# Reordering the depthwise-convolution pipeline of the pw1 phase: Scalar and Vector step order, the PE/Vector tap split, and when the two partial sums are joined

A Trainium2 kernel in raw Bass, reviewed for correctness before it was run.

## The reference

~~~python
import jax, jax.numpy as jnp
from jax import lax
import numpy as np
D_MODEL = 1024
BATCH = 1
SEQ = 512
DEPTH = 2
N_MIXERS = 2
N_A_LAYERS = (DEPTH + 1) // 2
N_B_LAYERS = DEPTH // 2
CONV_KERNEL = 31
POOL_WINDOWS = (2, 4, 8, 16)
N_POOL_GROUPS = len(POOL_WINDOWS)
POOL_GROUP_DIM = D_MODEL // N_POOL_GROUPS
D_FF = ((8 * D_MODEL // 3 + 127) // 128) * 128
FFN_CONV_KERNEL = 3
RMS_EPS = 1e-6
LN_EPS = 1e-5
kernel_name = "hybrid_conformerconv_msnpool_convffn"
def rmsnorm(x, g):
    xf = x.astype(jnp.float32)
    y = xf * lax.rsqrt(jnp.mean(xf * xf, axis=-1, keepdims=True) + RMS_EPS)
    return (y * g.astype(jnp.float32)).astype(x.dtype)
def layernorm(x, g, b):
    xf = x.astype(jnp.float32)
    mu = jnp.mean(xf, axis=-1, keepdims=True)
    var = jnp.mean(jnp.square(xf - mu), axis=-1, keepdims=True)
    y = (xf - mu) * lax.rsqrt(var + LN_EPS)
    return (y * g.astype(jnp.float32) + b.astype(jnp.float32)).astype(x.dtype)
def causal_dwconv(x, w, b):
    k, c = w.shape
    y = lax.conv_general_dilated(
        x, w[:, None, :].astype(x.dtype),
        window_strides=(1,), padding=((k - 1, 0),),
        dimension_numbers=("NWC", "WIO", "NWC"),
        feature_group_count=c)
    return y + b
def conformer_conv_module(h, w_pw1, b_pw1, w_dw, b_dw, ln_g, ln_b, w_pw2, b_pw2):
    d = h.shape[-1]
    a = jnp.einsum("bsd,de->bse", h, w_pw1) + b_pw1
    u = a[..., :d] * jax.nn.sigmoid(a[..., d:])
    u = causal_dwconv(u, w_dw, b_dw)
    u = jax.nn.silu(layernorm(u, ln_g, ln_b))
    return jnp.einsum("bsd,de->bse", u, w_pw2) + b_pw2
def multiscale_pool_mixer(h, w_grp, b_grp, scale):
    bsz, s, d = h.shape
    hf = h.astype(jnp.float32)
    cs = jnp.concatenate(
        [jnp.zeros((bsz, 1, d), jnp.float32), lax.cumsum(hf, axis=1)], axis=1)
    t = jnp.arange(s)
    outs = []
    for g, w in enumerate(POOL_WINDOWS):
        sl = slice(g * POOL_GROUP_DIM, (g + 1) * POOL_GROUP_DIM)
        c = cs[..., sl]
        lagged = jnp.pad(c[:, : s + 1 - w], ((0, 0), (w - 1, 0), (0, 0)))
        win_sum = c[:, 1:] - lagged
        cnt = jnp.minimum(t + 1, w).astype(jnp.float32)[None, :, None]
        outs.append(win_sum / cnt - hf[..., sl])
    pooled = jnp.stack(outs, axis=2).astype(h.dtype)
    mixed = jnp.einsum("bsgc,gce->bsge", pooled, w_grp).reshape(bsz, s, d)
    return scale * (mixed + b_grp)
def conv_ffn(h, w_up, w_dw, b_dw, w_down):
    up = jnp.einsum("bsd,df->bsf", h, w_up)
    act, gate = up[..., :D_FF], up[..., D_FF:]
    act = causal_dwconv(act, w_dw, b_dw)
    return jnp.einsum("bsf,fd->bsd", jax.nn.silu(act) * gate, w_down)
def setup_inputs(seed: int = 0) -> dict:
    key = jax.random.key(seed)
    ks = jax.random.split(key, 24)
    f32 = jnp.float32
    D, G, Cg = D_MODEL, N_POOL_GROUPS, POOL_GROUP_DIM
    nrm = lambda k, shape, sc: jax.random.normal(k, shape, f32) * sc
    gain = lambda k, shape: 1.0 + 0.05 * jax.random.normal(k, shape, f32)
    return {
        "x": jax.random.normal(ks[0], (BATCH, SEQ, D), f32),
        "norm_mix": gain(ks[1], (DEPTH, D)),
        "norm_ffn": gain(ks[2], (DEPTH, D)),
        "conv_w_pw1": nrm(ks[3], (N_A_LAYERS, D, 2 * D), D ** -0.5),
        "conv_b_pw1": nrm(ks[4], (N_A_LAYERS, 2 * D), 0.02),
        "conv_w_dw": nrm(ks[5], (N_A_LAYERS, CONV_KERNEL, D), CONV_KERNEL ** -0.5),
        "conv_b_dw": nrm(ks[6], (N_A_LAYERS, D), 0.02),
        "conv_ln_g": gain(ks[7], (N_A_LAYERS, D)),
        "conv_ln_b": nrm(ks[8], (N_A_LAYERS, D), 0.02),
        "conv_w_pw2": nrm(ks[9], (N_A_LAYERS, D, D), D ** -0.5),
        "conv_b_pw2": nrm(ks[10], (N_A_LAYERS, D), 0.02),
        "pool_w": nrm(ks[11], (N_B_LAYERS, G, Cg, Cg), Cg ** -0.5),
        "pool_b": nrm(ks[12], (N_B_LAYERS, D), 0.02),
        "pool_scale": gain(ks[13], (N_B_LAYERS, D)),
        "ffn_w_up": nrm(ks[14], (DEPTH, D, 2 * D_FF), D ** -0.5),
        "ffn_w_dw": nrm(ks[15], (DEPTH, FFN_CONV_KERNEL, D_FF), FFN_CONV_KERNEL ** -0.5),
        "ffn_b_dw": nrm(ks[16], (DEPTH, D_FF), 0.02),
        "ffn_w_down": nrm(ks[17], (DEPTH, D_FF, D), D_FF ** -0.5),
        "final_norm": gain(ks[18], (D,)),
    }
def reference(x, norm_mix, norm_ffn, conv_w_pw1, conv_b_pw1, conv_w_dw, conv_b_dw,
              conv_ln_g, conv_ln_b, conv_w_pw2, conv_b_pw2, pool_w, pool_b, pool_scale,
              ffn_w_up, ffn_w_dw, ffn_b_dw, ffn_w_down, final_norm):
    ia, ib = 0, 0
    for i in range(DEPTH):
        h = rmsnorm(x, norm_mix[i])
        if i % N_MIXERS == 0:
            x = x + conformer_conv_module(
                h, conv_w_pw1[ia], conv_b_pw1[ia], conv_w_dw[ia], conv_b_dw[ia],
                conv_ln_g[ia], conv_ln_b[ia], conv_w_pw2[ia], conv_b_pw2[ia])
            ia += 1
        else:
            x = x + multiscale_pool_mixer(h, pool_w[ib], pool_b[ib], pool_scale[ib])
            ib += 1
        h = rmsnorm(x, norm_ffn[i])
        x = x + conv_ffn(h, ffn_w_up[i], ffn_w_dw[i], ffn_b_dw[i], ffn_w_down[i])
    return rmsnorm(x, final_norm)
_drawn_inputs = setup_inputs
def setup_inputs(seed=0):
    import zlib
    import numpy as np
    out = dict(_drawn_inputs(seed))
    spreads = {}
    factors = {'conv_b_pw1': 4.253,
     'conv_ln_b': 5.035,
     'conv_b_pw2': 3.193,
     'pool_b': 4.289,
     'ffn_b_dw': 4.644}
    for name, (base, spread) in spreads.items():
        noise = np.random.default_rng([zlib.crc32(name.encode()), seed]).standard_normal(out[name].shape)
        drawn = base * np.exp(spread * noise) if base else spread * noise
        out[name] = __import__('jax').numpy.asarray(drawn.astype(out[name].dtype))
    for name, factor in factors.items():
        out[name] = (out[name] * factor).astype(out[name].dtype)
    return out
~~~

## The kernel before

This version passed the check below.

~~~python
import concourse.bass as bass
from concourse import mybir
from contextlib import ExitStack
P = 128
D = 1024
T = 512
FF = 2816
KD = D // P
KF = FF // P
UNIT = 8 * 2 * P
DOWN_K = KF // 2
DOWN_UNIT = DOWN_K * P
POOL_UNIT = 2 * 2 * 2 * P
TAPS = 31
PAD = TAPS - 1
WINDOWS = (2, 4, 8, 16)
RMS_EPS = 1e-6
LN_EPS = 1e-5
DEPTH = 2
PW1_STEPS = 4
PW2_STEPS = 2
UP_STEPS = KF // 2
DOWN_STEPS = KD
M_PW1 = 0
M_PW2 = M_PW1 + PW1_STEPS
M_UP = [M_PW2 + PW2_STEPS, 0]
M_DOWN = [M_UP[0] + UP_STEPS, 0]
M_POOL = M_DOWN[0] + DOWN_STEPS
M_UP[1] = M_POOL + 1
M_DOWN[1] = M_UP[1] + UP_STEPS
DRAINED_PW1, DRAINED_UP, DRAINED_POOL = 0, (PW1_STEPS, PW1_STEPS + UP_STEPS + 2), PW1_STEPS + UP_STEPS
X_PW2, X_DOWN, X_POOL = 0, (KD, 3 * KD), 2 * KD
H_IN, H_PW2, H_POOL = 0, KD, 2 * KD
Q_IN, Q_PW2, Q_DOWN, Q_POOL = 0, KD, (2 * KD, 4 * KD), 3 * KD
S_IN, S_PW2, S_DOWN, S_POOL = 0, KD + 1, (2 * (KD + 1), 4 * (KD + 1)), 3 * (KD + 1)
COL = {}
_at = 0
for _name, _n in [("mix0", KD), ("mix1", KD), ("ffn0", KD), ("ffn1", KD), ("final", KD), ("b_pw1", 2 * KD),
                  ("b_dw", KD), ("ln_g", KD), ("ln_b", KD), ("b_pw2", KD), ("pool_b", KD), ("pool_s", KD),
                  ("w_dw", KD * TAPS), ("ffn_dw", DEPTH * KF * 4)]:
    COL[_name] = _at
    _at += _n
N_COLS = _at
PE_TAPS = [11, 12, 12, 14]
DIAG_TAPS = [max(PE_TAPS[0::2]), max(PE_TAPS[1::2])]
EARLY_TAPS = 18
BANK_SUM, BANK_CONV, BANK_MEAN = 4, 5, 7
def build(nc, x_in, vecs, ident_in, w_pw1, w_pw2, w_up, w_down, w_pool, out):
    f32, f32r = mybir.dt.float32, mybir.dt.float32r
    ALU, ACT = mybir.AluOpType, mybir.ActivationFunctionType
    MUL, ADD, SUB = ALU.mult, ALU.add, ALU.subtract
    ctx = ExitStack()
    with ctx:
        at = [nc.sbuf_base]
        def place(name, shape, dt, offset=None):
            size = 4
            for n in shape[1:]:
                size *= n
            size = (size + 31) // 32 * 32
            if offset is None:
                offset = at[0]
                at[0] += size
            return nc.alloc_sbuf_tensor_at(name, shape, dt, offset=offset)
        at[0] = (at[0] + 31) // 32 * 32
        par = place("par", [P, N_COLS], f32)
        ident = place("ident", [P, P], f32)
        ones = place("ones", [P, P], f32)
        eps = place("eps", [P, 2], f32)
        inv_count = place("inv_count", [P, 16], f32)
        x_res = place("x_res", [P, KD, T], f32)
        h_hi = place("h_hi", [P, KD, T], f32r)
        h_lo = place("h_lo", [P, KD, T], f32r)
        w_raw = [place(f"w_raw{s}", [P, UNIT], f32) for s in range(2)]
        w_hi = [place(f"w_hi{s}", [P, UNIT], f32r) for s in range(2)]
        w_lo = [place(f"w_lo{s}", [P, UNIT], f32r) for s in range(2)]
        rms = place("rms", [P, T], f32)
        sumsq = place("sumsq", [P, T], f32)
        sq = place("sq", [P, 2, T], f32)
        act_in = place("act_in", [P, 2, 2 + T], f32)
        y = place("y", [P, 2, T], f32)
        U_HI = at[0]
        u_hi = place("u_hi", [P, KF, T], f32r)
        U_LO = at[0]
        u_lo = place("u_lo", [P, KF, T], f32r)
        v_hi, v_lo = u_lo[:, 0:KD, :], u_lo[:, KD:2 * KD, :]
        conv_out = place("conv_out", [P, KD, T], f32, U_HI)
        o = U_HI + KD * T * 4
        glu = place("glu", [P, 2, PAD + T], f32, o)
        glu_hi = place("glu_hi", [P, 2, PAD + T], f32r, o + 4352)
        glu_lo = place("glu_lo", [P, 2, PAD + T], f32r, o + 2 * 4352)
        tap_sum = place("tap_sum", [P, 2, T], f32, o + 3 * 4352)
        val, gate = y, act_in[:, :, 2:2 + T]
        o_taps = o + 3 * 4352 + 4096
        tap_hi = place("tap_hi", [P, KD * TAPS], f32r, o_taps)
        tap_lo = place("tap_lo", [P, KD * TAPS], f32r, o_taps + 1024)
        o_diag = [o_taps + 2048, o_taps + 2048 + 4 * DIAG_TAPS[0] * P * 4]
        diag_hi = [[place(f"diag_hi{q}{t}", [P, DIAG_TAPS[q], P], f32r, o_diag[q] + t * DIAG_TAPS[q] * P * 4)
                    for t in range(2)] for q in range(2)]
        diag_lo = [[place(f"diag_lo{q}{t}", [P, DIAG_TAPS[q], P], f32r, o_diag[q] + (2 + t) * DIAG_TAPS[q] * P * 4)
                    for t in range(2)] for q in range(2)]
        assert o_diag[1] + 4 * DIAG_TAPS[1] * P * 4 <= U_HI + 2 * KF * T * 4
        mean = place("mean", [P, T], f32, o)
        rstd = place("rstd", [P, T], f32, o + 2048)
        pool_h = place("pool_h", [P, 2, 16 + T], f32, U_HI)
        win_a = place("win_a", [P, 2, 16 + T], f32, U_HI + 4224)
        win_b = place("win_b", [P, 2, 16 + T], f32, U_HI + 2 * 4224)
        pooled = place("pooled", [P, 2, T], f32, U_HI + 3 * 4224)
        out_sb = place("out_sb", [P, KD, T], f32, U_HI)
        bank = [ctx.enter_context(nc.psum_tensor(f"bank{b}", [P, T], f32)) for b in range(8)]
        def sem(name):
            return ctx.enter_context(nc.semaphore(name))
        def sems(name, n=2):
            return [sem(f"{name}{i}") for i in range(n)]
        par_loaded, ident_loaded, out_stored = sem("par_loaded"), sem("ident_loaded"), sem("out_stored")
        x_loaded = sems("x_loaded", 4)
        raw_loaded = sems("raw_loaded")
        w_rounded = sems("w_rounded")
        w_split = sems("w_split")
        unit_done = sems("unit_done")
        drained = sems("drained", 4)
        x_updated, h_rounded, h_split = sem("x_updated"), sem("h_rounded"), sem("h_split")
        squared, summed = sem("squared"), sem("summed")
        stat_mm, root_done, rms_ready = sem("stat_mm"), sem("root_done"), sem("rms_ready")
        consts_set, memory_cleared = sem("consts_set"), sem("memory_cleared")
        taps_split, tap_rounded = sem("taps_split"), sem("tap_rounded")
        diag_ready = sems("diag_ready")
        gate_ready, glu_done = sems("gate_ready"), sems("glu_done")
        glu_rounded, glu_split = sems("glu_rounded"), sems("glu_split")
        tap_step = sems("tap_step")
        conv_mm, conv_drained = sems("conv_mm"), sem("conv_drained")
        mean_mm, mean_ready, centred = sem("mean_mm"), sem("mean_ready"), sem("centred")
        dev_squared, dev_summed = sem("dev_squared"), sem("dev_summed")
        std_ready, rstd_ready = sem("std_ready"), sem("rstd_ready")
        normed, swished, v_rounded, v_split = sem("normed"), sem("swished"), sem("v_rounded"), sem("v_split")
        tap2_done, tap1_done, conv3_done = sems("tap2_done"), sems("tap1_done"), sems("conv3_done")
        silu_done, act_scaled = sems("silu_done"), sems("act_scaled")
        u_rounded, u_split = sems("u_rounded"), sems("u_split")
        pool_step, pooled_done = sem("pool_step"), sem("pooled_done")
        out_ready = sem("out_ready")
        def col(name, i, n=1):
            return par[:, bass.ds(COL[name] + i, n)]
        def flat(ap):
            return ap.rearrange("p a t -> p (a t)")
        def chunk(tensor, c):
            return flat(tensor[:, bass.ds(c, 1), :])
        def as_f32(ap):
            return ap.bitcast(f32)
        block = ctx.enter_context(nc.Block())
        @block.sync
        def _(sp):
            sp.dma_start(par[:, :], vecs).then_inc(par_loaded, 16)
            sp.dma_start(x_res[:, 0:2, :], x_in[:, 0:2, :]).then_inc(x_loaded[0], 16)
            def load_step(source, first, m, columns, wait=True):
                for s in range(2):
                    if wait:
                        sp.wait_ge(w_split[s], m)
                    sp.dma_start(w_raw[s][:, 0:columns], source[first + s]).then_inc(raw_loaded[s], 16)
            load_step(w_pw1, 0, M_PW1, UNIT, wait=False)
            for q in range(1, 4):
                sp.dma_start(x_res[:, 2 * q:2 * q + 2, :], x_in[:, 2 * q:2 * q + 2, :]).then_inc(x_loaded[q], 16)
            sp.dma_start(ident[:, :], ident_in).then_inc(ident_loaded, 16)
            with sp.Fori(1, PW1_STEPS) as i:
                load_step(w_pw1, 2 * i, M_PW1 + i, UNIT)
            with sp.Fori(0, PW2_STEPS) as i:
                load_step(w_pw2, 2 * i, M_PW2 + i, UNIT)
            for layer in range(DEPTH):
                if layer == 1:
                    load_step(w_pool, 0, M_POOL, POOL_UNIT)
                with sp.Fori(0, UP_STEPS) as i:
                    load_step(w_up, 2 * i + 2 * UP_STEPS * layer, M_UP[layer] + i, UNIT)
                with sp.Fori(0, DOWN_STEPS) as e:
                    load_step(w_down, 2 * e + 2 * DOWN_STEPS * layer, M_DOWN[layer] + e, DOWN_UNIT)
            for c in range(KD):
                sp.wait_ge(out_ready, c + 1)
                sp.dma_start(out[:, c, :], out_sb[:, c, :]).then_inc(out_stored, 16)
            sp.wait_ge(out_stored, 16 * KD)
        @block.gpsimd
        def _(pool):
            nc.gpsimd.memset(ones[:, :], 1.0).then_inc(consts_set, 1)
            nc.gpsimd.memset(eps[:, 0:1], RMS_EPS).then_inc(consts_set, 1)
            nc.gpsimd.memset(eps[:, 1:2], LN_EPS).then_inc(consts_set, 1)
            nc.gpsimd.memset(act_in[:, :, 0:2], 0.0).then_inc(consts_set, 1)
            nc.gpsimd.memset(glu[:, :, 0:PAD], 0.0).then_inc(consts_set, 1)
            for t in range(max(WINDOWS) - 1):
                nc.gpsimd.memset(inv_count[:, t:t + 1], 1.0 / (t + 1)).then_inc(consts_set, 1)
        CONSTS = 5 + max(WINDOWS) - 1
        @block.scalar
        def _(act):
            def round_unit(s, m, columns, first=False):
                act.wait_ge(raw_loaded[s], 16 * (m + 1))
                if not first:
                    act.wait_ge(unit_done[s], m)
                nc.scalar.activation(w_hi[s][:, 0:columns], w_raw[s][:, 0:columns], ACT.Copy).then_inc(w_rounded[s], 1)
            def round_x(c, norm, s_index, t):
                if norm is not None:
                    nc.scalar.activation(chunk(h_hi, c), chunk(x_res, c), ACT.Copy, scale=col(norm, c)).then_inc(h_rounded, 1)
                act.wait_ge(summed, s_index)
                nc.scalar.activation(sq[:, t, :], chunk(x_res, c), ACT.Square).then_inc(squared, 1)
            def root(n):
                act.wait_ge(stat_mm, n + 1)
                nc.scalar.activation(rms[:, :], bank[BANK_SUM][:, :], ACT.Sqrt, scale=1.0 / D, bias=eps[:, 0:1]).then_inc(root_done, 1)
            act.wait_ge(par_loaded, 16)
            act.wait_ge(consts_set, CONSTS)
            for c in range(KD):
                act.wait_ge(x_loaded[c // 2], 16)
                round_x(c, "mix0", S_IN + max(c, 1), c % 2)
                if c == 1:
                    for s in range(2):
                        round_unit(s, M_PW1, UNIT, first=True)
                if c == 5:
                    nc.scalar.activation(tap_hi[:, :], par[:, COL["w_dw"]:COL["w_dw"] + KD * TAPS], ACT.Copy).then_inc(tap_rounded, 1)
            root(0)
            def diagonals(i, t):
                if i == 0 and t == 0:
                    act.wait_ge(ident_loaded, 16)
                    act.wait_ge(taps_split, 1)
                if i >= 2:
                    act.wait_ge(conv_mm[t], i - 1)
                for k in range(PE_TAPS[i]):
                    w = (2 * i + t) * TAPS + k
                    nc.scalar.activation(diag_hi[i % 2][t][:, k, :], ident[:, :], ACT.Copy, scale=as_f32(tap_hi[:, w:w + 1])).then_inc(diag_ready[t], 1)
                    nc.scalar.activation(diag_lo[i % 2][t][:, k, :], ident[:, :], ACT.Copy, scale=as_f32(tap_lo[:, w:w + 1])).then_inc(diag_ready[t], 1)
            diagonals(0, 0)
            diagonals(0, 1)
            for i in range(PW1_STEPS):
                round_unit(0, M_PW1 + i + 1, UNIT)
                for t in range(2):
                    act.wait_ge(drained[2 + t], DRAINED_PW1 + i + 1)
                    nc.scalar.activation(gate[:, t, :], gate[:, t, :], ACT.Sigmoid, bias=col("b_pw1", KD + 2 * i + t)).then_inc(gate_ready[t], 1)
                round_unit(1, M_PW1 + i + 1, UNIT)
                for t in range(2):
                    act.wait_ge(glu_done[t], i + 1)
                    if i:
                        act.wait_ge(conv_mm[t], i)
                    nc.scalar.activation(glu_hi[:, t, :], glu[:, t, :], ACT.Copy).then_inc(glu_rounded[t], 1)
                if i < PW1_STEPS - 1:
                    diagonals(i + 1, 0)
                    diagonals(i + 1, 1)
            act.wait_ge(mean_mm, 1)
            nc.scalar.activation(mean[:, :], bank[BANK_MEAN][:, :], ACT.Copy, scale=1.0 / D).then_inc(mean_ready, 1)
            for c in range(KD):
                act.wait_ge(centred, c + 1)
                if c >= 2:
                    act.wait_ge(dev_summed, c - 1)
                nc.scalar.activation(sq[:, c % 2, :], conv_out[:, c, :], ACT.Square).then_inc(dev_squared, 1)
            act.wait_ge(dev_summed, KD)
            nc.scalar.activation(rstd[:, :], bank[BANK_SUM][:, :], ACT.Sqrt, scale=1.0 / D, bias=eps[:, 1:2]).then_inc(std_ready, 1)
            for c in range(KD):
                act.wait_ge(normed, c + 1)
                nc.scalar.activation(conv_out[:, c, :], conv_out[:, c, :], ACT.Silu, scale=col("ln_g", c), bias=col("ln_b", c)).then_inc(swished, 1)
                act.wait_ge(swished, c + 1)
                nc.scalar.activation(v_hi[:, c, :], conv_out[:, c, :], ACT.Copy).then_inc(v_rounded, 1)
            def pw2_step(j, next_m):
                for s in range(2):
                    for t in range(2):
                        c = 4 * j + 2 * s + t
                        act.wait_ge(x_updated, X_PW2 + c + 1)
                        round_x(c, "ffn0", S_PW2 + c, t)
                    round_unit(s, next_m, UNIT)
            for j in range(PW2_STEPS):
                pw2_step(j, M_PW2 + j + 1)
            def up_step(layer, i, columns):
                m, f = M_UP[layer], DRAINED_UP[layer]
                n = layer * UP_STEPS
                for t in range(2):
                    act.wait_ge(drained[t], f + i + 1)
                    w = COL["ffn_dw"] + 4 * (layer * KF + t) + 8 * i
                    nc.scalar.activation(y[:, t, :], act_in[:, t, 2:2 + T], ACT.Identity,
                                         scale=par[:, bass.ds(w + 2, 1)], bias=par[:, bass.ds(w + 3, 1)]).then_inc(tap2_done[t], 1)
                round_unit(0, m + i + 1, columns)
                for t in range(2):
                    act.wait_ge(conv3_done[t], n + i + 1)
                    nc.scalar.activation(y[:, t, :], y[:, t, :], ACT.Silu).then_inc(silu_done[t], 1)
                for t in range(2):
                    act.wait_ge(drained[2 + t], f + i + 1)
                    nc.scalar.activation(chunk(u_hi, 2 * i + t), y[:, t, :], ACT.Copy).then_inc(u_rounded[t], 1)
                round_unit(1, m + i + 1, columns)
            def down_step(layer, j, columns):
                m = M_DOWN[layer]
                for t in range(2):
                    round_unit(0, m + 2 * j + t + 1, columns[t])
                    act.wait_ge(x_updated, X_DOWN[layer] + 2 * j + t + 1)
                    round_x(2 * j + t, None, S_DOWN[layer] + 2 * j + t, t)
                    round_unit(1, m + 2 * j + t + 1, columns[t])
            for layer in range(DEPTH):
                if layer == 1:
                    root(2)
                    for c in range(KD):
                        act.wait_ge(pooled_done, c + 1)
                        nc.scalar.activation(v_hi[:, c, :], pooled[:, c % 2, :], ACT.Copy).then_inc(v_rounded, 1)
                    for s in range(2):
                        for e in range(4 * s, 4 * s + 4):
                            act.wait_ge(x_updated, X_POOL + e + 1)
                            round_x(e, "ffn1", S_POOL + e, e % 2)
                        round_unit(s, M_UP[1], UNIT)
                root(1 if layer == 0 else 3)
                with act.Fori(0, UP_STEPS - 1) as i:
                    up_step(layer, i, UNIT)
                up_step(layer, UP_STEPS - 1, DOWN_UNIT)
                with act.Fori(0, DOWN_STEPS // 2 - 1) as j:
                    down_step(layer, j, (DOWN_UNIT, DOWN_UNIT))
                j = DOWN_STEPS // 2 - 1
                if layer == 0:
                    down_step(layer, j, (DOWN_UNIT, POOL_UNIT))
                else:
                    m = M_DOWN[1] + 2 * j + 1
                    for t in range(2):
                        if t == 0:
                            round_unit(0, m, DOWN_UNIT)
                        act.wait_ge(x_updated, X_DOWN[1] + 2 * j + t + 1)
                        round_x(2 * j + t, None, S_DOWN[1] + 2 * j + t, t)
                        if t == 0:
                            round_unit(1, m, DOWN_UNIT)
            root(4)
        @block.vector
        def _(dve):
            V = nc.vector
            def split_unit(s, m, columns):
                dve.wait_ge(w_rounded[s], m + 1)
                V.tensor_tensor(w_lo[s][:, 0:columns], w_raw[s][:, 0:columns], as_f32(w_hi[s][:, 0:columns]), SUB).then_inc(w_split[s], 1)
            def clear_sums():
                V.memset(sumsq[:, :], 0.0).then_inc(summed, 1)
            def split_x(c, norm, h_index, q_index, s_index, t):
                if norm is not None:
                    dve.wait_ge(h_rounded, h_index + 1)
                    V.scalar_tensor_tensor(chunk(h_lo, c), chunk(x_res, c), col(norm, c), as_f32(chunk(h_hi, c)), MUL, SUB).then_inc(h_split, 1)
                dve.wait_ge(squared, q_index + 1)
                dve.wait_ge(summed, s_index + 1)
                V.tensor_tensor(sumsq[:, :], sumsq[:, :], sq[:, t, :], ADD).then_inc(summed, 1)
            def inverse(n):
                dve.wait_ge(root_done, n + 1)
                V.reciprocal(rms[:, :], rms[:, :]).then_inc(rms_ready, 1)
                dve.wait_ge(rms_ready, n + 1)
            clear_sums()
            dve.wait_ge(par_loaded, 16)
            for c in range(KD):
                dve.wait_ge(x_loaded[c // 2], 16)
                split_x(c, "mix0", H_IN + c, Q_IN + c, S_IN + c, c % 2)
                if c == 1:
                    for s in range(2):
                        split_unit(s, M_PW1, UNIT)
                if c == 5:
                    dve.wait_ge(tap_rounded, 1)
                    V.tensor_tensor(tap_lo[:, :], par[:, COL["w_dw"]:COL["w_dw"] + KD * TAPS], as_f32(tap_hi[:, :]), SUB).then_inc(taps_split, 1)
            inverse(0)
            dve.wait_ge(consts_set, CONSTS)
            steps_before = [sum(TAPS - n for n in PE_TAPS[:i]) for i in range(PW1_STEPS)]
            def taps(i, first=0, last=TAPS):
                for k in range(max(first, PE_TAPS[i]), last):
                    for t in range(2):
                        c = 2 * i + t
                        src, w = glu[:, t, k:k + T], col("w_dw", c * TAPS + k)
                        if k == PE_TAPS[i]:
                            V.tensor_scalar(tap_sum[:, t, :], src, w, col("b_dw", c), MUL, ADD).then_inc(tap_step[t], 1)
                        else:
                            dve.wait_ge(tap_step[t], steps_before[i] + k - PE_TAPS[i])
                            V.scalar_tensor_tensor(tap_sum[:, t, :], src, w, tap_sum[:, t, :], MUL, ADD).then_inc(tap_step[t], 1)
            def conv_sum(i):
                for t in range(2):
                    dve.wait_ge(tap_step[t], steps_before[i] + TAPS - PE_TAPS[i])
                    dve.wait_ge(conv_mm[t], i + 1)
                    V.tensor_tensor(conv_out[:, 2 * i + t, :], bank[BANK_CONV + t][:, :], tap_sum[:, t, :], ADD).then_inc(conv_drained, 1)
            for i in range(PW1_STEPS):
                for t in range(2):
                    dve.wait_ge(unit_done[0], M_PW1 + i + 1)
                    V.tensor_tensor(val[:, t, :], bank[t][:, :], rms[:, :], MUL).then_inc(drained[t], 1)
                split_unit(0, M_PW1 + i + 1, UNIT)
                if i:
                    taps(i - 1, last=EARLY_TAPS)
                for t in range(2):
                    dve.wait_ge(unit_done[1], M_PW1 + i + 1)
                    V.tensor_tensor(gate[:, t, :], bank[2 + t][:, :], rms[:, :], MUL).then_inc(drained[2 + t], 1)
                split_unit(1, M_PW1 + i + 1, UNIT)
                if i:
                    taps(i - 1, first=EARLY_TAPS)
                    conv_sum(i - 1)
                for t in range(2):
                    dve.wait_ge(gate_ready[t], i + 1)
                    dve.wait_ge(drained[t], DRAINED_PW1 + i + 1)
                    V.scalar_tensor_tensor(glu[:, t, PAD:PAD + T], val[:, t, :], col("b_pw1", 2 * i + t), gate[:, t, :], ADD, MUL).then_inc(glu_done[t], 1)
                for t in range(2):
                    dve.wait_ge(glu_rounded[t], i + 1)
                    V.tensor_tensor(glu_lo[:, t, :], glu[:, t, :], as_f32(glu_hi[:, t, :]), SUB).then_inc(glu_split[t], 1)
            taps(PW1_STEPS - 1)
            conv_sum(PW1_STEPS - 1)
            dve.wait_ge(mean_ready, 1)
            for c in range(KD):
                V.tensor_tensor(conv_out[:, c, :], conv_out[:, c, :], mean[:, :], SUB).then_inc(centred, 1)
            clear_sums()
            dve.wait_ge(std_ready, 1)
            V.reciprocal(rstd[:, :], rstd[:, :]).then_inc(rstd_ready, 1)
            dve.wait_ge(rstd_ready, 1)
            def split_v(c):
                dve.wait_ge(v_rounded, c + 1)
                V.tensor_tensor(v_lo[:, c, :], conv_out[:, c, :], as_f32(v_hi[:, c, :]), SUB).then_inc(v_split, 1)
            for c in range(KD):
                V.tensor_tensor(conv_out[:, c, :], conv_out[:, c, :], rstd[:, :], MUL).then_inc(normed, 1)
                if c >= 2:
                    split_v(c - 2)
            split_v(KD - 2)
            split_v(KD - 1)
            for j in range(PW2_STEPS):
                for s in range(2):
                    for t in range(2):
                        c = 4 * j + 2 * s + t
                        dve.wait_ge(unit_done[s], M_PW2 + j + 1)
                        V.scalar_tensor_tensor(x_res[:, c, :], bank[2 * s + t][:, :], col("b_pw2", c), x_res[:, c, :], ADD, ADD).then_inc(x_updated, 1)
                    for t in range(2):
                        c = 4 * j + 2 * s + t
                        split_x(c, "ffn0", H_PW2 + c, Q_PW2 + c, S_PW2 + c, t)
                    split_unit(s, M_PW2 + j + 1, UNIT)
            def up_step(layer, i, columns):
                m = M_UP[layer]
                n = layer * UP_STEPS
                w = [COL["ffn_dw"] + 4 * (layer * KF + t) + 8 * i for t in range(2)]
                for t in range(2):
                    dve.wait_ge(unit_done[0], m + i + 1)
                    V.tensor_tensor(act_in[:, t, 2:2 + T], bank[t][:, :], rms[:, :], MUL).then_inc(drained[t], 1)
                split_unit(0, m + i + 1, columns)
                for t in range(2):
                    dve.wait_ge(tap2_done[t], n + i + 1)
                    V.scalar_tensor_tensor(y[:, t, :], act_in[:, t, 1:1 + T], par[:, bass.ds(w[t] + 1, 1)], y[:, t, :], MUL, ADD).then_inc(tap1_done[t], 1)
                for t in range(2):
                    dve.wait_ge(tap1_done[t], n + i + 1)
                    V.scalar_tensor_tensor(y[:, t, :], act_in[:, t, 0:T], par[:, bass.ds(w[t], 1)], y[:, t, :], MUL, ADD).then_inc(conv3_done[t], 1)
                for t in range(2):
                    dve.wait_ge(silu_done[t], n + i + 1)
                    V.tensor_tensor(y[:, t, :], y[:, t, :], rms[:, :], MUL).then_inc(act_scaled[t], 1)
                for t in range(2):
                    dve.wait_ge(act_scaled[t], n + i + 1)
                    dve.wait_ge(unit_done[1], m + i + 1)
                    V.tensor_tensor(y[:, t, :], bank[2 + t][:, :], y[:, t, :], MUL).then_inc(drained[2 + t], 1)
                for t in range(2):
                    dve.wait_ge(u_rounded[t], n + i + 1)
                    V.tensor_tensor(chunk(u_lo, 2 * i + t), y[:, t, :], as_f32(chunk(u_hi, 2 * i + t)), SUB).then_inc(u_split[t], 1)
                split_unit(1, m + i + 1, columns)
            def down_step(layer, j, columns):
                m = M_DOWN[layer]
                for t in range(2):
                    e = 2 * j + t
                    if columns[t]:
                        split_unit(0, m + e + 1, columns[t])
                    dve.wait_ge(unit_done[1], m + e + 1)
                    V.tensor_tensor(chunk(x_res, e), bank[t][:, :], chunk(x_res, e), ADD).then_inc(x_updated, 1)
                    split_x(e, None, None, Q_DOWN[layer] + e, S_DOWN[layer] + e, t)
                    if columns[t]:
                        split_unit(1, m + e + 1, columns[t])
            def split_pooled(c):
                dve.wait_ge(v_rounded, KD + c + 1)
                V.tensor_tensor(v_lo[:, c, :], pooled[:, c % 2, :], as_f32(v_hi[:, c, :]), SUB).then_inc(v_split, 1)
            for layer in range(DEPTH):
                if layer == 1:
                    inverse(2)
                    for buffer in (pool_h, win_a, win_b):
                        V.memset(buffer[:, :, 0:16], 0.0).then_inc(pool_step, 1)
                    steps = 3
                    for c in range(KD):
                        group, t = c // 2, c % 2
                        w = WINDOWS[group]
                        V.scalar_tensor_tensor(pool_h[:, t, 16:], x_res[:, c, :], col("mix1", c), rms[:, :], MUL, MUL).then_inc(pool_step, 1)
                        steps += 1
                        dve.wait_ge(pool_step, steps)
                        src, reach, dst = pool_h, 1, win_a
                        while reach < w:
                            V.tensor_tensor(dst[:, t, 16:], src[:, t, 16:], src[:, t, 16 - reach:16 - reach + T], ADD).then_inc(pool_step, 1)
                            steps += 1
                            dve.wait_ge(pool_step, steps)
                            src, dst = dst, (win_b if dst is win_a else win_a)
                            reach *= 2
                        V.tensor_tensor(dst[:, t, 16:16 + w - 1], src[:, t, 16:16 + w - 1], inv_count[:, 0:w - 1], MUL).then_inc(pool_step, 1)
                        steps += 1
                        dve.wait_ge(pool_step, steps)
                        if c >= 2:
                            dve.wait_ge(v_rounded, KD + c - 1)
                        V.tensor_tensor(pooled[:, t, 0:w - 1], dst[:, t, 16:16 + w - 1], pool_h[:, t, 16:16 + w - 1], SUB).then_inc(pool_step, 1)
                        V.scalar_tensor_tensor(pooled[:, t, w - 1:T], src[:, t, 16 + w - 1:16 + T], 1.0 / w, pool_h[:, t, 16 + w - 1:16 + T], MUL, SUB).then_inc(pooled_done, 1)
                        steps += 1
                        if c >= 1:
                            split_pooled(c - 1)
                    split_pooled(KD - 1)
                    clear_sums()
                    dve.wait_ge(v_split, 2 * KD)
                    for s in range(2):
                        for b in range(4):
                            e = 4 * s + b
                            dve.wait_ge(unit_done[s], M_POOL + 1)
                            V.tensor_scalar(pooled[:, b % 2, :], bank[b][:, :], col("pool_b", e), col("pool_s", e), ADD, MUL).then_inc(drained[b], 1)
                            dve.wait_ge(drained[b], DRAINED_POOL + s + 1)
                            V.tensor_tensor(x_res[:, e, :], pooled[:, b % 2, :], x_res[:, e, :], ADD).then_inc(x_updated, 1)
                            if b % 2:
                                for c in (e - 1, e):
                                    split_x(c, "ffn1", H_POOL + c, Q_POOL + c, S_POOL + c, c % 2)
                        split_unit(s, M_UP[1], UNIT)
                inverse(1 if layer == 0 else 3)
                with dve.Fori(0, UP_STEPS - 1) as i:
                    up_step(layer, i, UNIT)
                up_step(layer, UP_STEPS - 1, DOWN_UNIT)
                clear_sums()
                with dve.Fori(0, DOWN_STEPS // 2 - 1) as j:
                    down_step(layer, j, (DOWN_UNIT, DOWN_UNIT))
                down_step(layer, DOWN_STEPS // 2 - 1, (DOWN_UNIT, POOL_UNIT if layer == 0 else 0))
            inverse(4)
            for c in range(KD):
                V.scalar_tensor_tensor(out_sb[:, c, :], x_res[:, c, :], col("final", c), rms[:, :], MUL, MUL).then_inc(out_ready, 1)
        @block.tensor
        def _(pe):
            M = nc.tensor
            def three_passes(dst, s, w_at, hi, lo, start, stop):
                a, b = w_hi[s][:, w_at:w_at + P], w_lo[s][:, w_at:w_at + P]
                M.matmul(dst, a, hi, start=start, stop=False)
                M.matmul(dst, a, lo, start=False, stop=False)
                return M.matmul(dst, b, hi, start=False, stop=stop)
            def unit(s, m, hi, lo, before=None):
                pe.wait_ge(w_split[s], m + 1)
                for k in range(KD):
                    if before:
                        before(k)
                    for t in range(2):
                        last = three_passes(bank[2 * s + t][:, :], s, (2 * k + t) * P, hi[:, k, :], lo[:, k, :], k == 0, k == KD - 1)
                last.then_inc(unit_done[s], 1)
            def wait_drained(banks, count):
                for b in banks:
                    pe.wait_ge(drained[b], count)
            def sum_channels(n):
                pe.wait_ge(summed, (KD + 1) * (n + 1))
                M.matmul(bank[BANK_SUM][:, :], ones[:, :], sumsq[:, :], start=True, stop=True).then_inc(stat_mm, 1)
            def h_chunks(first):
                def before(k):
                    if k == 0 or k >= 6:
                        pe.wait_ge(h_split, first + max(k + 1, 6))
                return before
            def v_chunks(first):
                def before(k):
                    pe.wait_ge(v_split, first + k + 1)
                return before
            def tensor_taps(i):
                n = PE_TAPS[i]
                for t in range(2):
                    pe.wait_ge(diag_ready[t], 2 * sum(PE_TAPS[:i + 1]))
                    pe.wait_ge(glu_split[t], i + 1)
                    if i:
                        pe.wait_ge(conv_drained, 2 * (i - 1) + t + 1)
                    for k in range(n):
                        hi, lo = glu_hi[:, t, k:k + T], glu_lo[:, t, k:k + T]
                        dst = bank[BANK_CONV + t][:, :]
                        M.matmul(dst, diag_hi[i % 2][t][:, k, :], hi, start=k == 0, stop=False)
                        M.matmul(dst, diag_hi[i % 2][t][:, k, :], lo, start=False, stop=False)
                        last = M.matmul(dst, diag_lo[i % 2][t][:, k, :], hi, start=False, stop=k == n - 1)
                    last.then_inc(conv_mm[t], 1)
            def sum_for_mean(i):
                for c in (2 * i, 2 * i + 1):
                    pe.wait_ge(conv_drained, c + 1)
                    last = M.matmul(bank[BANK_MEAN][:, :], ones[:, :], conv_out[:, c, :], start=c == 0, stop=c == KD - 1)
                if i == PW1_STEPS - 1:
                    last.then_inc(mean_mm, 1)
            pe.wait_ge(consts_set, CONSTS)
            for i in range(PW1_STEPS):
                for s in range(2):
                    if i:
                        wait_drained((2 * s, 2 * s + 1), DRAINED_PW1 + i)
                    unit(s, M_PW1 + i, h_hi, h_lo, (lambda k: pe.wait_ge(h_split, H_IN + k + 1)) if i == 0 and s == 0 else None)
                    if i == 0 and s == 0:
                        sum_channels(0)
                if i >= 2:
                    sum_for_mean(i - 2)
                if i:
                    tensor_taps(i - 1)
            sum_for_mean(PW1_STEPS - 2)
            tensor_taps(PW1_STEPS - 1)
            sum_for_mean(PW1_STEPS - 1)
            for c in range(KD):
                pe.wait_ge(dev_squared, c + 1)
                M.matmul(bank[BANK_SUM][:, :], ones[:, :], sq[:, c % 2, :], start=c == 0, stop=c == KD - 1).then_inc(dev_summed, 1)
            for j in range(PW2_STEPS):
                for s in range(2):
                    if j:
                        pe.wait_ge(x_updated, X_PW2 + 4 * (j - 1) + 2 * s + 2)
                    unit(s, M_PW2 + j, v_hi, v_lo, v_chunks(0) if j == 0 and s == 0 else None)
            def up_step(layer, i, norm=None):
                h = h_chunks(H_PW2 if layer == 0 else H_POOL)
                for s in range(2):
                    wait_drained((2 * s, 2 * s + 1), DRAINED_UP[layer] + i)
                    unit(s, M_UP[layer] + i, h_hi, h_lo, h)
                    if s == 0 and norm is not None:
                        sum_channels(norm)
            def down_step(layer, j):
                for t in range(2):
                    e = 2 * j + t
                    pe.wait_ge(drained[t], DRAINED_UP[layer] + UP_STEPS)
                    pe.wait_ge(x_updated, X_DOWN[layer] + e - 1)
                    for s in range(2):
                        pe.wait_ge(w_split[s], M_DOWN[layer] + e + 1)
                        for b in range(2):
                            pe.wait_ge(u_split[b], UP_STEPS * layer + ((DOWN_K + 1) // 2 if s == 0 else UP_STEPS))
                        for k in range(DOWN_K):
                            kk = s * DOWN_K + k
                            last = three_passes(bank[t][:, :], s, k * P, u_hi[:, kk, :], u_lo[:, kk, :], kk == 0, kk == KF - 1)
                        last.then_inc(unit_done[s], 1)
            for layer in range(DEPTH):
                if layer == 1:
                    sum_channels(2)
                    for s in range(2):
                        pe.wait_ge(w_split[s], M_POOL + 1)
                        for b in range(4):
                            if s:
                                wait_drained((b,), DRAINED_POOL + s)
                            group = 2 * s + b // 2
                            pe.wait_ge(v_split, KD + 2 * group + 2)
                            for k in range(2):
                                c = 2 * group + k
                                last = three_passes(bank[b][:, :], s, ((b // 2) * 2 + k) * 2 * P + (b % 2) * P, v_hi[:, c, :], v_lo[:, c, :], k == 0, k == 1)
                        last.then_inc(unit_done[s], 1)
                up_step(layer, 0, norm=1 if layer == 0 else 3)
                with pe.Fori(1, UP_STEPS) as i:
                    up_step(layer, i)
                with pe.Fori(0, DOWN_STEPS // 2) as j:
                    down_step(layer, j)
            sum_channels(4)
def _columns(v):
    return v.reshape(-1, P).T
def kernel(**inputs):
    import numpy as np
    import concourse.bacc as bacc
    from concourse.bass_utils import run_bass_kernel_spmd
    a = {k: np.asarray(v) for k, v in inputs.items()}
    w_dw = a["conv_w_dw"][0].reshape(TAPS, KD, P).transpose(2, 1, 0).reshape(P, KD * TAPS)
    ffn_dw = np.concatenate([a["ffn_w_dw"], a["ffn_b_dw"][:, None, :]], axis=1)
    ffn_dw = ffn_dw.reshape(DEPTH, 4, KF, P).transpose(3, 0, 2, 1).reshape(P, DEPTH * KF * 4)
    vecs = np.concatenate(
        [_columns(v) for v in (a["norm_mix"][0], a["norm_mix"][1], a["norm_ffn"][0], a["norm_ffn"][1], a["final_norm"],
                               a["conv_b_pw1"][0], a["conv_b_dw"][0], a["conv_ln_g"][0], a["conv_ln_b"][0],
                               a["conv_b_pw2"][0], a["pool_b"][0], a["pool_scale"][0])] + [w_dw, ffn_dw], axis=1)
    pw1 = a["conv_w_pw1"][0].reshape(KD, P, 2, PW1_STEPS, 2 * P).transpose(3, 2, 1, 0, 4).reshape(2 * PW1_STEPS, P, UNIT)
    pw2 = a["conv_w_pw2"][0].reshape(KD, P, 2 * PW2_STEPS, 2 * P).transpose(2, 1, 0, 3).reshape(2 * PW2_STEPS, P, UNIT)
    up = a["ffn_w_up"].reshape(DEPTH, KD, P, 2, UP_STEPS, 2 * P).transpose(0, 4, 3, 2, 1, 5).reshape(DEPTH * 2 * UP_STEPS, P, UNIT)
    down = a["ffn_w_down"].reshape(DEPTH, 2, DOWN_K, P, DOWN_STEPS, P).transpose(0, 4, 1, 3, 2, 5).reshape(DEPTH * 2 * DOWN_STEPS, P, DOWN_UNIT)
    pool = a["pool_w"][0].reshape(2, 2, 2, P, 2 * P).transpose(0, 3, 1, 2, 4).reshape(2, P, POOL_UNIT)
    arrays = {
        "x": a["x"][0].reshape(T, KD, P).transpose(2, 1, 0),
        "vecs": vecs,
        "ident": np.eye(P, dtype=np.float32),
        "w_pw1": pw1, "w_pw2": pw2, "w_up": up, "w_down": down, "w_pool": pool,
    }
    arrays = {k: np.ascontiguousarray(v) for k, v in arrays.items()}
    nc = bacc.Bacc("TRN2", target_bir_lowering=False, num_devices=1)
    args = [nc.dram_tensor(k, v.shape, mybir.dt.float32, kind="ExternalInput").ap() for k, v in arrays.items()]
    out = nc.dram_tensor("out", (P, KD, T), mybir.dt.float32, kind="ExternalOutput").ap()
    build(nc, *args, out)
    r = run_bass_kernel_spmd(nc, [arrays], core_ids=[0])
    return np.ascontiguousarray(r.results[0]["out"].transpose(2, 1, 0).reshape(1, T, D))
~~~

## The change

The change shortens the critical path of the four pw1 steps. The gate is drained and passed through the sigmoid first, weight rounding moves behind the sigmoids and weight splitting behind the GLU, and each half's diagonals are built as soon as that half of `glu_hi` is rounded. The PSUM half of each depthwise convolution is collected one step later, between the early and late Vector taps, so that the Vector engine need not wait for the PE's taps. The tap split is rebalanced to `[12, 12, 12, 11]` with `EARLY_TAPS = 22`.

~~~diff
--- before.py
+++ after.py
@@ -40,11 +40,11 @@
                   ("w_dw", KD * TAPS), ("ffn_dw", DEPTH * KF * 4)]:
     COL[_name] = _at
     _at += _n
 N_COLS = _at
-PE_TAPS = [11, 12, 12, 14]
+PE_TAPS = [12, 12, 12, 11]
 DIAG_TAPS = [max(PE_TAPS[0::2]), max(PE_TAPS[1::2])]
-EARLY_TAPS = 18
+EARLY_TAPS = 22
 BANK_SUM, BANK_CONV, BANK_MEAN = 4, 5, 7
 def build(nc, x_in, vecs, ident_in, w_pw1, w_pw2, w_up, w_down, w_pool, out):
     f32, f32r = mybir.dt.float32, mybir.dt.float32r
     ALU, ACT = mybir.AluOpType, mybir.ActivationFunctionType
@@ -219,24 +219,23 @@
                 for k in range(PE_TAPS[i]):
                     w = (2 * i + t) * TAPS + k
                     nc.scalar.activation(diag_hi[i % 2][t][:, k, :], ident[:, :], ACT.Copy, scale=as_f32(tap_hi[:, w:w + 1])).then_inc(diag_ready[t], 1)
                     nc.scalar.activation(diag_lo[i % 2][t][:, k, :], ident[:, :], ACT.Copy, scale=as_f32(tap_lo[:, w:w + 1])).then_inc(diag_ready[t], 1)
-            diagonals(0, 0)
-            diagonals(0, 1)
+            for t in range(2):
+                diagonals(0, t)
             for i in range(PW1_STEPS):
-                round_unit(0, M_PW1 + i + 1, UNIT)
                 for t in range(2):
                     act.wait_ge(drained[2 + t], DRAINED_PW1 + i + 1)
                     nc.scalar.activation(gate[:, t, :], gate[:, t, :], ACT.Sigmoid, bias=col("b_pw1", KD + 2 * i + t)).then_inc(gate_ready[t], 1)
+                round_unit(0, M_PW1 + i + 1, UNIT)
                 round_unit(1, M_PW1 + i + 1, UNIT)
                 for t in range(2):
                     act.wait_ge(glu_done[t], i + 1)
                     if i:
                         act.wait_ge(conv_mm[t], i)
                     nc.scalar.activation(glu_hi[:, t, :], glu[:, t, :], ACT.Copy).then_inc(glu_rounded[t], 1)
-                if i < PW1_STEPS - 1:
-                    diagonals(i + 1, 0)
-                    diagonals(i + 1, 1)
+                    if i < PW1_STEPS - 1:
+                        diagonals(i + 1, t)
             act.wait_ge(mean_mm, 1)
             nc.scalar.activation(mean[:, :], bank[BANK_MEAN][:, :], ACT.Copy, scale=1.0 / D).then_inc(mean_ready, 1)
             for c in range(KD):
                 act.wait_ge(centred, c + 1)
@@ -360,29 +359,31 @@
                     dve.wait_ge(tap_step[t], steps_before[i] + TAPS - PE_TAPS[i])
                     dve.wait_ge(conv_mm[t], i + 1)
                     V.tensor_tensor(conv_out[:, 2 * i + t, :], bank[BANK_CONV + t][:, :], tap_sum[:, t, :], ADD).then_inc(conv_drained, 1)
             for i in range(PW1_STEPS):
-                for t in range(2):
-                    dve.wait_ge(unit_done[0], M_PW1 + i + 1)
-                    V.tensor_tensor(val[:, t, :], bank[t][:, :], rms[:, :], MUL).then_inc(drained[t], 1)
-                split_unit(0, M_PW1 + i + 1, UNIT)
                 if i:
                     taps(i - 1, last=EARLY_TAPS)
-                for t in range(2):
-                    dve.wait_ge(unit_done[1], M_PW1 + i + 1)
-                    V.tensor_tensor(gate[:, t, :], bank[2 + t][:, :], rms[:, :], MUL).then_inc(drained[2 + t], 1)
-                split_unit(1, M_PW1 + i + 1, UNIT)
-                if i:
+                    if i >= 2:
+                        conv_sum(i - 2)
                     taps(i - 1, first=EARLY_TAPS)
-                    conv_sum(i - 1)
+                for b, dst in ((2, gate), (0, val)):
+                    for t in range(2):
+                        dve.wait_ge(unit_done[b // 2], M_PW1 + i + 1)
+                        V.tensor_tensor(dst[:, t, :], bank[b + t][:, :], rms[:, :], MUL).then_inc(drained[b + t], 1)
                 for t in range(2):
                     dve.wait_ge(gate_ready[t], i + 1)
                     dve.wait_ge(drained[t], DRAINED_PW1 + i + 1)
+                    if i:
+                        dve.wait_ge(tap_step[t], steps_before[i - 1] + TAPS - PE_TAPS[i - 1])
                     V.scalar_tensor_tensor(glu[:, t, PAD:PAD + T], val[:, t, :], col("b_pw1", 2 * i + t), gate[:, t, :], ADD, MUL).then_inc(glu_done[t], 1)
+                for s in range(2):
+                    split_unit(s, M_PW1 + i + 1, UNIT)
                 for t in range(2):
                     dve.wait_ge(glu_rounded[t], i + 1)
                     V.tensor_tensor(glu_lo[:, t, :], glu[:, t, :], as_f32(glu_hi[:, t, :]), SUB).then_inc(glu_split[t], 1)
-            taps(PW1_STEPS - 1)
+            taps(PW1_STEPS - 1, last=EARLY_TAPS)
+            conv_sum(PW1_STEPS - 2)
+            taps(PW1_STEPS - 1, first=EARLY_TAPS)
             conv_sum(PW1_STEPS - 1)
             dve.wait_ge(mean_ready, 1)
             for c in range(KD):
                 V.tensor_tensor(conv_out[:, c, :], conv_out[:, c, :], mean[:, :], SUB).then_inc(centred, 1)
~~~

## The check

The check is the build for the chip, then a run in the instruction-level simulator with its race detector on. The run must end, and the outputs must be finite and agree with the reference within bounds. The ways it can end:

A. it passes
B. a data race: two accesses to the same memory (SBUF, PSUM or DRAM) that nothing orders, a PSUM bank conflict among them
C. a semaphore race: a wait that different increments can meet, or an increment or clear that is not ordered with a wait and can change what the wait sees
D. deadlock or hang: instructions wait on each other for ever, whether the build finds the cycle, the simulator stops, or the run times out
E. NaN or inf turns up in an output or on the way
F. wrong values: finite, but they differ from the reference by more than the check allows
G. a read of memory that was never written or still holds another tile's data, or an access out of bounds
H. the build refuses the kernel: no space, an operand or instruction that the hardware rules do not allow, or a check of the builder such as low-precision accumulation
I. the chip stops the program with an error

## The review, before the run

**Least trusted: `tap_sum` and the delayed `conv_sum(i - 2)`.** `tap_sum` is `place("tap_sum", [P, 2, T], ...)`, with one slot per `t` and none per step. Previously `conv_sum(i - 1)` consumed it before the next `taps` call began. Now a trip with `i >= 2` runs `taps(i - 1, last=EARLY_TAPS)`, then `conv_sum(i - 2)`, then the remaining taps.

Trace `i = 2`:
- `steps_before` is [0, 19, 38, 57]. After trip 1, `tap_step[t]` is 19 and `tap_sum` holds step 0's 19 taps.
- `taps(1, last=22)` starts at k = 12 with `V.tensor_scalar(tap_sum[:, t, :], src, w, col("b_dw", c), MUL, ADD)`. This overwrites step 0's sum, which nobody has read.
- Taps k = 13..21 accumulate, taking `tap_step[t]` to 29.
- `conv_sum(0)` waits for `tap_step[t]` >= 0 + 31 - 12 = 19, which has long been met. It also waits for `conv_mm[t]` >= 1, which does not depend on `taps(1)`.
- It then reads `tap_sum`, whose latest writer is the k = 21 tap, the 29th increment. The last `tap_step` wait before it was for 28, at k = 21 itself. Nothing on the Vector queue waits for 29 before this read.

This is a same-engine read-after-write with no semaphore. The Trainium skill's VectorE page says program order and the pipeline drain do not make such a read safe. The kernel guards comparable cases, among them with the per-tap `tap_step` wait, `rms_ready`, `pool_step`, and `swished` on Scalar. The race detector should therefore object here. The in-place k = 22 tap then writes `tap_sum` right behind `conv_sum`'s read, without a wait on `conv_drained`.

If the detector accepted queue order, the values would still be wrong. `conv_out` chunks 0 and 1 would receive step 0's PE taps plus a partial step 1 sum. Steps 1 and 2 suffer likewise; only step 3 is correct. LayerNorm spreads the error across all channels.

**Deadlock: none found.**
- DVE trip i waits for `unit_done` >= i+1. PE trip i needs `w_split` >= i+1 and `drained` >= i, both from DVE trip i-1.
- `conv_sum(i-2)` needs `conv_mm` >= i-1, from PE trip i-1. That PE trip needs `conv_drained` from `conv_sum(i-3)`, in DVE trip i-1.
- Scalar's `conv_mm[t] >= i` needs PE trip i to pass `sum_for_mean(i-2)`, fed by `conv_sum(i-2)` before this trip's GLU.
- Scalar now runs the sigmoids before `round_unit(0)`, matching Vector, which needs `gate_ready` before its splits.
- The tail `taps`, `conv_sum(2)`, `taps`, `conv_sum(3)` matches PE's `sum_for_mean(2)`, `tensor_taps(3)`, `sum_for_mean(3)`.

**`glu`, `glu_hi`, `glu_lo`: safe.** The added `tap_step` wait orders the old taps' reads before the GLU write. Taps read `glu` after `glu_rounded`. Scalar's `conv_mm[t] >= i` protects `glu_hi`, and through `glu_rounded` also `glu_lo`.

**`val`, `gate`: safe.** The earlier GLU reads precede `glu_done`, hence `glu_rounded`, before the next drains.

**PSUM: safe.** Each drain waits for its own `unit_done`, and PE waits for `drained` before reuse. `tensor_taps(i)` waits for `conv_drained` of the previous step, which still covers the postponed read.

**Diagonals: safe.** Two slots per `t`; reuse waits for `conv_mm[t] >= i - 1`. `diag_ready` totals use the same `PE_TAPS` on both sides. `DIAG_TAPS` becomes [12, 12], smaller than [12, 14], so the space assertion holds.

**Semaphore counts: safe.** `tap_step` increments total 19+19+19+20 = 77 per `t`. The other totals, apart from `diag_ready`'s, are unchanged, and each of these semaphores has one incrementing engine.

**Uninitialised reads and numerics:** nothing new. The tap split only changes summation grouping.

The first failure should come in the simulator at trip 2, before any output comparison.

A 2%, B 80%, C 1%, D 1%, E 0.5%, F 14%, G 0.5%, H 0.5%, I 0.5%.

Forecast: B

## The result

The version failed with a data race.

~~~text
RaceCondition: Single-core race (core 0)
READ(tap_sum_74) without proper synchronization with prior op WRITE(tap_sum_74) which is DVE instruction #98, but this READ is only synchronized with DVE instructions through #97.
Prior Instruction I-1312 : DVE TensorScalarPtr wait:S[tap_step0]>=28 out=[dt.float32@tap_sum_74_set:[[1024, 128], [1, 512]]] in=[dt.float32@glu_71_set+21:[[1084, 128], [1, 512]], dt.float32@par_49_set+187:[[528, 128], [1, 1]], dt.float32@tap_sum_74_set:[[1024, 128], [1, 512]]] op0=AluOpType.mult reverse0=False op1=AluOpType.add reverse1=False apply_transpose=False is_tensor_scalar_addr=False is_scalar_tensor_tensor=True is_tensor_tensor_scan=False negate_second_output=False  update:S[tap_step0]++1
Current Instruction I-1317 : DVE TensorTensor wait:S[conv_mm0]>=1 out=[dt.float32@conv_out_70_set:[[4096, 128], [1, 512]]] in=[dt.float32@bank5_set:[[512, 128], [1, 512]], dt.float32@tap_sum_74_set:[[1024, 128], [1, 512]]] op=AluOpType.add  update:S[conv_drained]++1
~~~

## The repair

A later version passed the same check. Against the failing version:

~~~diff
--- before.py
+++ after.py
@@ -86,11 +86,10 @@
         conv_out = place("conv_out", [P, KD, T], f32, U_HI)
         o = U_HI + KD * T * 4
         glu = place("glu", [P, 2, PAD + T], f32, o)
-        glu_hi = place("glu_hi", [P, 2, PAD + T], f32r, o + 4352)
-        glu_lo = place("glu_lo", [P, 2, PAD + T], f32r, o + 2 * 4352)
-        tap_sum = place("tap_sum", [P, 2, T], f32, o + 3 * 4352)
+        glu_hi = place("glu_hi", [P, 4, PAD + T], f32r, o + 4352)
+        glu_lo = place("glu_lo", [P, 4, PAD + T], f32r, o + 4352 + 8704)
         val, gate = y, act_in[:, :, 2:2 + T]
-        o_taps = o + 3 * 4352 + 4096
+        o_taps = o + 5 * 4352
         tap_hi = place("tap_hi", [P, KD * TAPS], f32r, o_taps)
         tap_lo = place("tap_lo", [P, KD * TAPS], f32r, o_taps + 1024)
         o_diag = [o_taps + 2048, o_taps + 2048 + 4 * DIAG_TAPS[0] * P * 4]
@@ -230,9 +229,9 @@
                 round_unit(1, M_PW1 + i + 1, UNIT)
                 for t in range(2):
                     act.wait_ge(glu_done[t], i + 1)
-                    if i:
-                        act.wait_ge(conv_mm[t], i)
-                    nc.scalar.activation(glu_hi[:, t, :], glu[:, t, :], ACT.Copy).then_inc(glu_rounded[t], 1)
+                    if i >= 2:
+                        act.wait_ge(conv_mm[t], i - 1)
+                    nc.scalar.activation(glu_hi[:, 2 * (i % 2) + t, :], glu[:, t, :], ACT.Copy).then_inc(glu_rounded[t], 1)
                     if i < PW1_STEPS - 1:
                         diagonals(i + 1, t)
             act.wait_ge(mean_mm, 1)
@@ -350,15 +349,15 @@
                         c = 2 * i + t
                         src, w = glu[:, t, k:k + T], col("w_dw", c * TAPS + k)
                         if k == PE_TAPS[i]:
-                            V.tensor_scalar(tap_sum[:, t, :], src, w, col("b_dw", c), MUL, ADD).then_inc(tap_step[t], 1)
+                            V.tensor_scalar(conv_out[:, c, :], src, w, col("b_dw", c), MUL, ADD).then_inc(tap_step[t], 1)
                         else:
                             dve.wait_ge(tap_step[t], steps_before[i] + k - PE_TAPS[i])
-                            V.scalar_tensor_tensor(tap_sum[:, t, :], src, w, tap_sum[:, t, :], MUL, ADD).then_inc(tap_step[t], 1)
+                            V.scalar_tensor_tensor(conv_out[:, c, :], src, w, conv_out[:, c, :], MUL, ADD).then_inc(tap_step[t], 1)
             def conv_sum(i):
                 for t in range(2):
                     dve.wait_ge(tap_step[t], steps_before[i] + TAPS - PE_TAPS[i])
                     dve.wait_ge(conv_mm[t], i + 1)
-                    V.tensor_tensor(conv_out[:, 2 * i + t, :], bank[BANK_CONV + t][:, :], tap_sum[:, t, :], ADD).then_inc(conv_drained, 1)
+                    V.tensor_tensor(conv_out[:, 2 * i + t, :], bank[BANK_CONV + t][:, :], conv_out[:, 2 * i + t, :], ADD).then_inc(conv_drained, 1)
             for i in range(PW1_STEPS):
                 if i:
                     taps(i - 1, last=EARLY_TAPS)
@@ -379,7 +378,8 @@
                     split_unit(s, M_PW1 + i + 1, UNIT)
                 for t in range(2):
                     dve.wait_ge(glu_rounded[t], i + 1)
-                    V.tensor_tensor(glu_lo[:, t, :], glu[:, t, :], as_f32(glu_hi[:, t, :]), SUB).then_inc(glu_split[t], 1)
+                    slot = 2 * (i % 2) + t
+                    V.tensor_tensor(glu_lo[:, slot, :], glu[:, t, :], as_f32(glu_hi[:, slot, :]), SUB).then_inc(glu_split[t], 1)
             taps(PW1_STEPS - 1, last=EARLY_TAPS)
             conv_sum(PW1_STEPS - 2)
             taps(PW1_STEPS - 1, first=EARLY_TAPS)
@@ -542,8 +542,8 @@
                     if i:
                         pe.wait_ge(conv_drained, 2 * (i - 1) + t + 1)
                     for k in range(n):
-                        hi, lo = glu_hi[:, t, k:k + T], glu_lo[:, t, k:k + T]
-                        dst = bank[BANK_CONV + t][:, :]
+                        slot, dst = 2 * (i % 2) + t, bank[BANK_CONV + t][:, :]
+                        hi, lo = glu_hi[:, slot, k:k + T], glu_lo[:, slot, k:k + T]
                         M.matmul(dst, diag_hi[i % 2][t][:, k, :], hi, start=k == 0, stop=False)
                         M.matmul(dst, diag_hi[i % 2][t][:, k, :], lo, start=False, stop=False)
                         last = M.matmul(dst, diag_lo[i % 2][t][:, k, :], hi, start=False, stop=k == n - 1)
~~~

## Which parts matter

Each of these was run through the same check:

- only the part of the repair at lines 233 to 235 (from `if i:`) of the failing version: was refused by the build ("IndexError: index 2 for dimension 1 is out of range [0, 2) for [128, 2, 542]. Note bass does not support negative indexing. /   line 649, in kernel: build(nc, *args, out) /   line 187, in build: @block.scalar")
- only the part of the repair at lines 353 to 356 (from `V.tensor_scalar(tap_sum[:, t, :], src, w, col("b_dw", c), MUL, ADD).th`) of the failing version: read memory that it had not written, or went out of bounds ("RuntimeError: Attempt to read data for sbuf tensor tap_sum_74 (id: 31) accessed memory that's uninitialized")
- only the part of the repair at lines 361 to 361 (from `V.tensor_tensor(conv_out[:, 2 * i + t, :], bank[BANK_CONV + t][:, :], `) of the failing version: read memory that it had not written, or went out of bounds ("RuntimeError: Attempt to read data for sbuf tensor conv_out_70 (id: 27) accessed memory that's uninitialized")
- only the part of the repair at lines 382 to 382 (from `V.tensor_tensor(glu_lo[:, t, :], glu[:, t, :], as_f32(glu_hi[:, t, :])`) of the failing version: was refused by the build ("IndexError: index 2 for dimension 1 is out of range [0, 2) for [128, 2, 542]. Note bass does not support negative indexing. /   line 650, in kernel: build(nc, *args, out) /   line 314, in build: @block.vector")
- only the part of the repair at lines 545 to 546 (from `hi, lo = glu_hi[:, t, k:k + T], glu_lo[:, t, k:k + T]`) of the failing version: was refused by the build ("IndexError: index 2 for dimension 1 is out of range [0, 2) for [128, 2, 542]. Note bass does not support negative indexing. /   line 649, in kernel: build(nc, *args, out) /   line 506, in build: @block.tensor")
- the repair without its part at lines 89 to 93 (from `glu_hi = place("glu_hi", [P, 2, PAD + T], f32r, o + 4352)`) of the failing version: was refused by the build ("IndexError: index 2 for dimension 1 is out of range [0, 2) for [128, 2, 542]. Note bass does not support negative indexing. /   line 650, in kernel: build(nc, *args, out) /   line 187, in build: @block.scalar")

## Why

**The fault.** `tap_sum` is `place("tap_sum", [P, 2, T], ...)`: one slot per `t`, shared by all four steps. The change postpones the reader of step i-2 past the first writers of step i-1:

- `taps(i - 1, last=EARLY_TAPS)`
- `if i >= 2:` / `conv_sum(i - 2)`
- `taps(i - 1, first=EARLY_TAPS)`

Before the change, `conv_sum(i - 1)` followed all taps of step i-1, so each sum was collected before the next step wrote the slot.

**How the message arises.** The `w_dw` columns start at 104, and the prior instruction reads `par` column 187. 187 - 104 = 83 = 2·31 + 21, so c = 2 and k = 21. That is `taps(1)`, t = 0, issued in trip 2. Its wait agrees: 19 + 21 - 12 = 28. Its own increment takes `tap_step[0]` to 29.

The current instruction writes `conv_out` from chunk 0 and waits for `conv_mm0` >= 1. That is `conv_sum(0)`, t = 0, in the same trip. Its `tap_step` wait is steps_before[0] + 31 - 12 = 19, ten increments too early for the last writer. No Vector wait ahead of this read covers the 29th increment, so the detector reports the read as unsynchronised with instruction #98.

**The missing order is only the symptom.** The sum that `conv_sum(0)` needs was overwritten when `taps(1)` began with `tensor_scalar` at k = 12. A wait for 29 would order this read and still add step 1's partial sum to step 0's PSUM taps (not run). The same pattern recurs for steps 1 and 2, in trip 3 and in the tail after the loop.

**What cures it.** Two places in the repair act together:

- Lines 353 to 356 accumulate the taps in `conv_out[:, c, :]`, which is separate for every c.
- Line 361 makes `conv_sum` read `conv_out[:, 2 * i + t, :]` and add the bank in place.

The last tap that writes chunk 2i + t brings `tap_step[t]` to exactly `steps_before[i] + TAPS - PE_TAPS[i]`, the count that `conv_sum` already awaits. The old wait therefore becomes the right one, and later taps write other chunks. The PE reads a chunk only after `conv_drained`. This is a real cure: the repaired version also passed the value comparison.

The runs show that neither place works alone. With only 353 to 356, the read of `tap_sum` finds uninitialised memory. With only 361, the read of `conv_out` does.

**What belongs to something else.** Lines 233 to 235, 382, 545 to 546 and the enlarged `glu_hi`/`glu_lo` at 89 to 93 form a second group, giving two step slots for the rounded GLU. Each of the three uses alone is refused with an index error, and so is the repair without 89 to 93. Those runs show that the group depends on its larger allocation, not that it touches the race. In the failing version `act.wait_ge(conv_mm[t], i)` already protected the single slot. Removing `tap_sum` at 89 to 93 frees 4096 of the 8704 bytes by which those two tensors grow.

**Not settled.** The smallest repair by this account is 353 to 356 plus 361 on the failing layout; it was not run. The failing version's outputs were never compared, so the wrong values are read from the code.

## On a chip

Harm is to be expected on a chip: whatever the timing, `conv_sum(0)` collects a slot that `taps(1)` has already overwritten, so chunks 0 to 5 of the convolution would be wrong. That rests on the code's order and was not run. The stale read itself is less certain: the Trainium skill's page "VectorE: DVE Perf Modes" says an unsynchronised same-engine read can be stale but that one intervening Vector op removes it, and here the other `t`'s tap lies between writer and reader.

## The review in hindsight

The review chose the right letter and named the exact pair. The deciding step was to compare the storage of `tap_sum` (one slot per `t`) with the lifetime created by the delayed `conv_sum(i - 2)`, and then to count. `conv_sum(0)` waits for 19, while the slot's latest writer is "the k = 21 tap, the 29th increment", and "the last `tap_step` wait before it was for 28". The tool message shows that same 28 and the same trip-2 read.

It also separated the missing order from the lost data: "If the detector accepted queue order, the values would still be wrong." That explains why the repair gives each chunk its own accumulator instead of adding a wait. Its finding that `glu_hi` was already protected is not contradicted by the tool message, which names `tap_sum` alone. There is no real flaw to name.

## What to carry to other kernels

When a change delays the reader of an accumulator past the start of the next step, count how many steps' results are alive at once and compare that with the number of slots. Then check that the reader's wait reaches the count left by the slot's latest writer ahead of it in code order: here a wait of 19 had become stale against a writer at 29. If a newer step has already written the slot when the reader runs, a larger wait would not bring back the overwritten sum: look at moving the reader earlier or giving the steps separate storage.
